# A change to a kernel

A Trainium2 kernel in raw Bass for eight cores. Each change is traced through the code before it is run; then its result is given, and at the end why.

## The inputs

From the reference program:

~~~python
D_MODEL = 1024
BATCH = 8
SEQ = 2048
DEPTH = 1
DEC_BATCH = 128
DEC_SEQ = 8
PAST_LEN = 16384
N_MEM = 256
GLA_HEADS = 4
GLA_DK = D_MODEL // 2 // GLA_HEADS
GLA_DV = D_MODEL // GLA_HEADS
GLA_QK = GLA_HEADS * GLA_DK
GLA_V = GLA_HEADS * GLA_DV
GLA_GATE_RANK = 16
GLA_TAU = 16.0
RET_HEADS = 4
RET_DK = D_MODEL // 2 // RET_HEADS
RET_DV = D_MODEL // RET_HEADS
RET_QK = RET_HEADS * RET_DK
RET_V = RET_HEADS * RET_DV
XA_HEADS = 4
XA_DH = D_MODEL // XA_HEADS
D_FF = 4 * D_MODEL
CHUNK = 64
ROPE_BASE = 10000.0
EPS = 1e-6
IN_WIDTHS = (GLA_QK, GLA_QK, GLA_V, GLA_V, GLA_GATE_RANK, RET_QK, RET_QK, RET_V, RET_V, D_MODEL, D_MODEL)
N_IN = 2 * GLA_QK + 2 * GLA_V + GLA_GATE_RANK + 2 * RET_QK + 2 * RET_V + 2 * D_MODEL
def setup_inputs(seed: int = 0) -> dict:
    key = jax.random.key(seed)
    ks = jax.random.split(key, 32)
    f32 = jnp.float32
    def w(k, shape, fan_in):
        return jax.random.normal(k, shape, f32) * (fan_in ** -0.5)
    def gain(k, shape):
        return 1.0 + 0.01 * jax.random.normal(k, shape, f32)
    return {
        "x_prompt": jax.random.normal(ks[0], (BATCH, SEQ, D_MODEL), f32),
        "x_sample": jax.random.normal(ks[1], (DEC_BATCH, DEC_SEQ, D_MODEL), f32),
        "state_gla": 0.1 * jax.random.normal(ks[2], (DEPTH, DEC_BATCH, GLA_HEADS, GLA_DK, GLA_DV), f32),
        "state_ret": 0.1 * jax.random.normal(ks[3], (DEPTH, DEC_BATCH, RET_HEADS, RET_DK, RET_DV), f32),
        "cache_mem_k": jax.random.normal(ks[4], (DEPTH, DEC_BATCH, N_MEM, XA_HEADS, XA_DH), f32),
        "cache_mem_v": jax.random.normal(ks[5], (DEPTH, DEC_BATCH, N_MEM, XA_HEADS, XA_DH), f32),
        "mem_prompt": jax.random.normal(ks[6], (BATCH, N_MEM, D_MODEL), f32),
        "w_in": w(ks[7], (DEPTH, D_MODEL, N_IN), D_MODEL),
        "w_gla_a2": w(ks[8], (DEPTH, GLA_GATE_RANK, GLA_QK), GLA_GATE_RANK),
        "b_gla_a": 0.01 * jax.random.normal(ks[9], (DEPTH, GLA_QK), f32),
        "g_gla_head": gain(ks[10], (DEPTH, GLA_HEADS, GLA_DV)),
        "g_ret_head": gain(ks[11], (DEPTH, RET_HEADS, RET_DV)),
        "w_mix_out": w(ks[12], (DEPTH, D_MODEL, D_MODEL), D_MODEL),
        "w_xq": w(ks[13], (DEPTH, D_MODEL, D_MODEL), D_MODEL),
        "w_xk": w(ks[14], (DEPTH, D_MODEL, D_MODEL), D_MODEL),
        "w_xv": w(ks[15], (DEPTH, D_MODEL, D_MODEL), D_MODEL),
        "w_xo": w(ks[16], (DEPTH, D_MODEL, D_MODEL), D_MODEL),
        "g_mem": gain(ks[17], (DEPTH, D_MODEL)),
        "w_up": w(ks[18], (DEPTH, D_MODEL, D_FF), D_MODEL),
        "w_down": w(ks[19], (DEPTH, D_FF, D_MODEL), D_FF),
        "g_pre_mix": gain(ks[20], (DEPTH, D_MODEL)),
        "g_post_mix": gain(ks[21], (DEPTH, D_MODEL)),
        "g_pre_xa": gain(ks[22], (DEPTH, D_MODEL)),
        "g_post_xa": gain(ks[23], (DEPTH, D_MODEL)),
        "g_pre_ffn": gain(ks[24], (DEPTH, D_MODEL)),
        "g_post_ffn": gain(ks[25], (DEPTH, D_MODEL)),
    }
~~~

## The kernel

This version passes the check below. Parts that the changes do not touch are left out, as marked.

~~~python
import numpy as np
from contextlib import ExitStack
import concourse.bass as bass
import concourse.mybir as mybir
from concourse.bass_utils import run_bass_kernel_spmd
F32 = mybir.dt.float32
BF16 = mybir.dt.bfloat16
AF = mybir.ActivationFunctionType
ALU = mybir.AluOpType
AX = mybir.AxisListType
D = 1024
EPS = 1e-6
# ... lines 13 to 46 left out
    def up(self, *key):
        self.n += 1
        self.at[key] = self.n
        return self.sem, 1
# ... lines 51 to 109 left out
def emit(nc, consts, known, book):
# ... lines 111 to 163 left out
    with ExitStack() as ph:
# ... lines 165 to 193 left out
        m.T = [ms([128, 512], F32) for _ in range(2)]
# ... lines 195 to 246 left out
        t2.p = [ms([128, 4, 256], BF16) for _ in range(2)]
        t2.KV += [ms([128, 2, D], BF16) for _ in range(NKV - 4)]
        t2.tmp = [ms([128, D], F32) for _ in range(2)]
        t2.xn = [ms([128, D], BF16) for _ in range(5)]
        t2.hf = [ms([128, 8, 128], BF16) for _ in range(2)]
        t2.gpost["g_post_xa"] = ms([128, D], F32)
        t2.mx = ms([128, 12], F32)
        t2.sm = ms([128, 12], F32)
        t2.rc = ms([128, 12], F32)
        t2.Zq = [ms([128, 8, 128], BF16) for _ in range(NZ)]
        t2.qTs = ms([128, 8, 128], BF16)
        t2.ps = ms([128, 4, 256], BF16)
        t2.pTs = ms([128, 8, 128], BF16)
        t2.junk = ms([128, D], BF16)
    t3 = Mem()
    with ExitStack() as ph:
        def ms(shape, dt):
            return sb(shape, dt, ph)
        UP0 = ms([128, 3, 8, 512], BF16)
        t3.hT = ms([128, 4, 8, 128], BF16)
        t3.DN = [ms([128, 4, D], BF16) for _ in range(5)]
        t3.uT = ms([128, 32, 512], BF16)
        t3.sq = [ms([128, 512], BF16) for _ in range(2)]
        t3.DN += [ms([128, 4, D], BF16) for _ in range(2)]
        t3.x = [ms([128, D], F32) for _ in range(3)]
        t3.tmp = [ms([128, D], F32) for _ in range(2)]
        t3.g = ms([128, D], F32)
        t3.junk = ms([128, D], BF16)
    def w_up_piece(f):
        if f < 3:
            return UP0[:, f, :, :]
        s, o = ((2, f - 3), (0, f - 5), (1, 0))[(f - 3) // 2]
        return W[:, s, 4 * o:4 * o + 4, :].rearrange("p k n -> p (k n)").rearrange("p (k n) -> p k n", n=512)
    def w_dn_piece(f):
        if f == 0:
            return W[:, 1, 4:8, :]
        return t3.DN[f - 1][:]
    phase = Phases(sig)
    ld_c = sig("ld_const"); ld_gp = sig("ld_premixrow"); ld_cb = sig("ld_constbf"); ld_x = [sig("ld_x%d" % i) for i in range(3)]
    ld_w = [sig("ld_wslot%d" % i) for i in range(3)]; ld_gain = {a: sig("ld_gain" + a) for a in "GR"}
    ld_S = [sig("ld_state%d" % q) for q in range(4)]; st_S = [sig("st_state%d" % q) for q in range(4)]
    st_m = [sig("st_merged%d" % i) for i in range(3)]; st_kv = [sig("st_memkv%d" % i) for i in range(2)]
    st_fin = {a: sig("st_finalstate" + a) for a in "GR"}
    p_nT = sig("p_normT"); p_c = sig("p_proj"); p_T = sig("p_qkT"); p_S = sig("p_scores")
    p_U = sig("p_update"); p_o = sig("p_out")
    a_sq = sig("a_sumsq"); a_gal = sig("a_gal"); a_z = sig("a_expz"); a_ln = sig("a_softplus")
    a_eb = sig("a_expcum"); a_gx = sig("a_expdecay"); a_T = sig("a_tanh"); a_v = sig("a_v")
    a_Sb = sig("a_statecast"); a_ss = sig("a_headsumsq"); a_fin = sig("a_finalstate")
    a_mk = sig("a_memkv"); a_hT = sig("a_hT"); a_qkT = sig("a_retqkT")
    d_0 = sig("d_init"); d_xn = sig("d_xn"); d_hT = sig("d_hT"); d_sc = sig("d_scan"); d_q = sig("d_q")
    d_k = sig("d_k"); d_rot = sig("d_rotparts"); d_T = sig("d_qkT"); d_AT = sig("d_AT"); d_P = sig("d_state")
    d_u = sig("d_gateprod"); d_w = sig("d_gate"); d_bn = sig("d_bnstats"); d_mA = sig("d_glaout")
    d_Zk = sig("d_maskedkeys"); d_on = sig("d_retout"); d_m = sig("d_merged")
    g_0 = sig("g_init"); g_rs = sig("g_rstd"); g_b = sig("g_midcum"); g_rot = sig("g_rot"); g_G = sig("g_gain")
    g_t = sig("g_step")
    ld_t = sig("ld_tailconst"); ld_m = [sig("ld_merged%d" % i) for i in range(3)]; ld_r = [sig("ld_resid%d" % i) for i in range(8)]
    st_x = [sig("st_resid%d" % i) for i in range(8)]; st_h = [sig("st_ffnin%d" % i) for i in range(2)]
    ld_kv = [sig("ld_kv%d" % i) for i in range(NKV)]; ld_xs = sig("ld_samplex"); st_xs = sig("st_samplex"); ld_v = sig("ld_promptv"); ld_up = [sig("ld_up%d" % i) for i in range(8)]
    ld_dn = [sig("ld_dn%d" % i) for i in range(8)]; ld_h = sig("ld_ffnin"); ld_x2 = [sig("ld_x2_%d" % i) for i in range(3)]
    st_y = [sig("st_y%d" % i) for i in range(3)]
    p_tr = sig("p_transposes"); p_mm = sig("p_tileout"); p_xq = sig("p_xq"); p_sc = sig("p_xscore"); p_pv = sig("p_xov")
    p_up = sig("p_up"); p_dn = sig("p_down")
    a_2 = sig("a_post"); a_xq = sig("a_xq"); a_ex = sig("a_xexp"); a_pv = sig("a_xov"); a_kT = sig("a_kT"); a_up = sig("a_square"); a_xn = sig("a_xn")
    d_2 = sig("d_post"); d_tr = sig("d_transposed"); d_xq = sig("d_xq"); d_mx = sig("d_max"); d_p = sig("d_probs"); d_pv = sig("d_xov")
    d_up = sig("d_up")
    g_2 = sig("g_rstd2"); g_x = sig("g_resid"); g_z = sig("g_maskq")
    def hT_done(n):
        return a_hT(n) if n % 2 else d_hT(n)
    def pl(c):
        return PLACE[c] % 4
    def drained(c):
        t = c[0]
        if t == "gal":
            return a_gal(c[1])
        if t == "z":
            return a_z(c[1], c[2])
        if t == "q":
            return d_q(c[1])
        if t == "k":
            return d_k(c[1])
# ... lines 327 to 333 stand in the diff
    def load_index(u):
        return 2 * u[0] + (u[1] == "R")
    def wslot(n):
        return W[:, n % 3, :, :]
    def is_core(u):
        return u is not None and u[1] in "GR"
    def before(u, kinds="GR"):
        i = UNITS.index(u) - 1
        while i >= 0 and UNITS[i][1] not in kinds:
            i -= 1
        return UNITS[i] if i >= 0 else None
    def before_same(u):
        i = UNITS.index(u) - 1
        while i >= 0 and not (UNITS[i][1] == u[1] and (UNITS[i][2] < 4) == (u[2] < 4)):
            i -= 1
        return UNITS[i] if i >= 0 else None
    def out_read(u, hf):
        if u[2] == 4:
            return d_on(u, 0) if u[1] == "R" else d_mA(u, 0)
        return d_on(u, 2 * hf + 1) if u[1] == "R" else d_mA(u, 2 * hf + 1)
    def state_read(u, hf):
        if u[2] == 4:
            return d_P(u, 13 if hf == 0 else 15)
        return d_P(u, 2 * hf + 1)
    SAMPLES = [u for u in UNITS if u[2] == 4]
    def gal_rows(j, n=17):
        p0 = 32 * (j % 4)
        return m.galT[p0:p0 + n, :]
    def gal_of(j, n):
        return gal_rows(j, n)[:, 0:512] if j < 4 else gal_rows(j, n)[:, 512:640]
    TILES = [(b, i) for b in range(5) for i in range(ntile(b))]
    ST = (4, 0)
    MORD = [ST] + TILES[:16]
    FORD = TILES[:15] + [ST, (3, 3)]
    SEQ_K = [(0, 1, 2), (3, 4, 5), (6, 7), ()]
    SEQ_V = [[(0, 1, 2), (3, 4, 5), (6, 7), ()], [(8, 9, 10), (11, 12, 13), (14, 15), ()]]
    def k_seqs(b, i):
        return [8 * b + j for j in SEQ_K[i]] if b < 2 else []
    def v_seqs(b, i):
        return SEQ_V[b - 2][i] if b >= 2 else ()
    def tn(t):
        return 4 * t[0] + t[1]
    def pe_chunk(pe, c):
        n = PLACE[c]
        b = n % 4
        if n >= 4:
            pe.wait_ge(*drained(CHUNKS[n - 4]))
        t = c[0]
        if t == "gal":
            c0, nt = BLK[c[1]]
            for k in range(8):
                mm = pe.matmul(out=bank(b)[0:16, 0:nt], lhsT=m.wga[:, k, :], rhs=m.hT[:, k, c0:c0 + nt], start=(k == 0), stop=(k == 7))
        elif t == "z":
            c0, nt = BLK[c[2]]
            h = c[1]
            mm = pe.matmul(out=bank(b)[:, 0:nt], lhsT=gal_rows(c[2])[:, 640 + h * 128:640 + (h + 1) * 128], rhs=gal_of(c[2], 17), start=True, stop=True)
        elif t == "mk":
            sl = wslot(8)
            for k in range(8):
                mm = pe.matmul(out=bank(b), lhsT=m.memT[:, k, c[2] * 128:(c[2] + 1) * 128], rhs=sl[:, k, c[3] * 512:(c[3] + 1) * 512], start=(k == 0), stop=(k == 7))
        else:
            u = c[1]
            sl = wslot(load_index(u))
            c0, nt = BLK[u[2]]
            def tok(i, off, w0, w):
                for k in range(8):
                    mm = pe.matmul(out=bank(b)[:, off:off + w], lhsT=m.hT[:, k, c0 + i * 128:c0 + (i + 1) * 128], rhs=sl[:, k, w0:w0 + w], start=(k == 0), stop=(k == 7))
                return mm
            def feat(off, w0):
                for k in range(8):
                    mm = pe.matmul(out=bank(b)[:, off:off + nt], lhsT=sl[:, k, w0:w0 + 128], rhs=m.hT[:, k, c0:c0 + nt], start=(k == 0), stop=(k == 7))
                return mm
            if t == "q":
                mm = feat(0, 0)
            elif t == "k":
                mm = feat(0, 128)
            elif t == "qk" and u[1] == "G":
                feat(0, 0)
                mm = feat(128, 128)
            elif t == "qk":
# ... lines 414 to 589 left out
    def expz(act, h, j):
# ... lines 591 to 594 left out
        act.activation(out=m.E[:, c0:c0 + nt], in_=bank(pl(("z", h, j)))[:, 0:nt], func=AF.Exp, scale=-1.0).then_inc(*a_z.up(h, j))
# ... lines 596 to 598 left out
    def decays(act, h):
# ... lines 600 to 603 left out
        act.activation(out=m.gx[:], in_=m.mg[:], func=AF.Exp, scale=-1.0 / 16).then_inc(*a_gx.up(h))
    def expcum(act, u):
        h, a, b = u
        c0, nt = BLK[b]
        act.wait_ge(*g_b(h, b))
        i = UNITS.index(u)
        prev = [v for v in UNITS[:i] if v[1] == "G"]
        if prev:
            act.wait_ge(*d_k(prev[-1], "kd") if prev[-1][2] == 4 else d_k(prev[-1]))
        if b == 0 and h:
            act.wait_ge(*a_fin(h - 1))
        act.activation(out=m.eb[:, 0:nt], in_=m.E[:, c0:c0 + nt], func=AF.Exp, scale=-1.0 / 16).then_inc(*a_eb.up(u, 0))
        if b == 4 and h:
            act.wait_ge(*d_P((h - 1, "G", 4), 15))
        act.activation(out=m.enb[:, 0:nt], in_=m.E[:, c0:c0 + nt], func=AF.Exp, scale=1.0 / 16).then_inc(*a_eb.up(u, 1))
        if b == 4:
            act.activation(out=m.s_ex[:], in_=m.s_rem[:], func=AF.Exp, scale=-1.0 / 16).then_inc(*a_eb.up(u, 2))
            act.activation(out=m.s_el[:], in_=m.E[:, c0:c0 + nt].rearrange("p (j c) -> p j c", c=8)[:, :, 7], func=AF.Exp, scale=-1.0 / 16).then_inc(*a_eb.up(u, 3))
    def act_period(act, u, w):
        def cast(i):
            h, a, b = w
            act.wait_ge(*d_P(w, i - 1))
            prev = before_same(w)
            if prev is not None:
                act.wait_ge(*p_o(prev, 1))
            sc = m.gx[:, 4 * b + i:4 * b + i + 1] if a == "G" else GAMMA[h] ** 128
            act.activation(out=m.Sb[a][:, i, :], in_=m.P[a][:], func=AF.Copy, scale=sc).then_inc(*a_Sb.up(w, i))
        def cast_next():
            h, a, b = w
            act.wait_ge(*d_P(w, 3))
            if b < 3:
                if not (h == 0 and b == 0):
                    act.wait_ge(*p_o(w, 0))
                sc = m.gx[:, 4 * b + 4:4 * b + 5] if a == "G" else GAMMA[h] ** 128
                act.activation(out=m.Sb[a][:, 0, :], in_=m.P[a][:], func=AF.Copy, scale=sc).then_inc(*a_Sb.up((h, a, b + 1), 0))
            elif a == "G":
                if h:
                    act.wait_ge(*st_fin["G"](h - 1))
                act.activation(out=m.fin[:], in_=m.P["G"][:], func=AF.Copy, scale=m.eb[:, 511:512]).then_inc(*a_fin.up(h))
        def sumsq(hf):
            act.wait_ge(*p_o(w, hf))
            prev = before_same(w)
            for i in (2 * hf, 2 * hf + 1):
                if prev is not None:
                    act.wait_ge(*g_rs(prev, hf))
                own_sq(w, i)
                act.activation(out=m.junk[:], in_=bank(6 + hf)[:, (i % 2) * 256:(i % 2) * 256 + 256], func=AF.Square, accum_out=ss[:, 20 + i:21 + i]).then_inc(*a_ss.up(w, i))
        def own_sq(v, i):
            n = SQS.index((v, i))
            if n:
                act.wait_ge(*a_ss(*SQS[n - 1]))
        def qkT():
            prev = before_same(w)
            act.wait_ge(*p_T(w))
            if prev is not None:
                act.wait_ge(*p_o(prev, 1))
            act.activation(out=m.qkT[:].rearrange("p i c -> p (i c)"), in_=bank16(4), func=AF.Copy).then_inc(*a_qkT.up(w))
        def cast_states(q):
            h, a, b = w
            act.wait_ge(*ld_S[q](w))
            i = SAMPLES.index(w)
            if q >= 2:
                act.wait_ge(*p_o(w, q - 2))
            elif i:
                act.wait_ge(*p_o(SAMPLES[i - 1], q + 2))
            act.activation(out=m.SB[q % 2][:], in_=m.S[q][:], func=AF.Copy, scale=1.0 if a == "G" else GAMMA[h] ** 8).then_inc(*a_Sb.up(w, q))
        def sumsq_s():
            prev = before_same(w)
            act.wait_ge(*p_o(w, 3))
            if prev is not None:
                act.wait_ge(*g_rs(prev, 0))
            own_sq(w, 0)
            act.activation(out=m.junk[:], in_=bank(6)[:, 0:256], func=AF.Square, accum_out=ss[:, 24:25]).then_inc(*a_ss.up(w, 0))
        def chunk(c):
            b = bank(pl(c))
            t = c[0]
            if t in ("q", "k", "qk"):
                return
            if t == "z":
                expz(act, c[1], c[2])
                return
            act.wait_ge(*p_c(*c))
            if t == "rA":
# ... lines 687 to 693 stand in the diff
                if prev is not None:
                    act.wait_ge(*p_o(prev, hf if u[2] < 4 else 3))
                    act.wait_ge(*p_U(prev, hf if u[2] < 4 else 7))
                kind = "s" if u[2] == 4 else "p"
                dst = m.s_v[:] if u[2] == 4 else m.v[u[1]][:, 2 * hf:2 * hf + 2, :].rearrange("p i v -> p (i v)")
                sc = 1.0 if u[1] == "G" else m.vsc[kind][:, u[0]:u[0] + 1]
                act.activation(out=dst, in_=b[:, 0:256] if u[2] == 4 else b, func=AF.Copy, scale=sc).then_inc(*a_v.up(u, hf))
            else:
                j = (2 * c[2] + c[3]) % 2
                if c[2]:
                    act.wait_ge(*st_kv[c[3]](c[1], 0))
                else:
                    act.wait_ge(*(a_eb((3, "G", 1), 1) if c[1] == "MK" else st_kv[c[3]]("MK", 1)))
                act.activation(out=m.kf[j], in_=b, func=AF.Copy).then_inc(*a_mk.up(*c[1:]))
        mine = []
        if w is not None and w[2] < 4:
            if w[1] == "R":
                qkT()
                mine = [lambda: cast(1), lambda: cast(2), lambda: cast(3), cast_next]
            else:
                mine = [lambda: cast(1), lambda: cast(2), lambda: cast(3), cast_next, lambda: sumsq(0), lambda: None, lambda: sumsq(1)]
        elif w is not None:
            cast_states(0)
            cast_states(1)
            mine = [lambda: cast_states(2), lambda: cast_states(3)]
            if w[1] == "G":
                mine += [lambda: None, lambda: None, lambda: None, lambda: None, sumsq_s]
        if u is not None:
            if u[1:] == ("R", 0) and u[0]:
                expcum(act, (u[0], "G", 4))
            if u[1] == "R" and u[2] in (1, 2):
                expcum(act, (u[0], "G", u[2] + 1))
            if u[1] == "R" and u[2] == 3 and u[0] < 3:
                softplus(act, u[0] + 1)
            for c in _chunks_of(u):
                chunk(c)
                if mine and c[0] in ("rA", "v", "mk"):
                    mine.pop(0)()
        while mine:
            mine.pop(0)()
        if u is not None:
            if u == FIRST:
                decays(act, 0)
                expcum(act, (0, "G", 0))
            if u == (0, "G", 0):
                expcum(act, (0, "G", 4))
            if u[1:] == ("G", 4):
                expcum(act, (u[0], "G", 1))
            if u[1:] == ("R", 3) and u[0] < 3:
                decays(act, u[0] + 1)
                expcum(act, (u[0] + 1, "G", 0))
    SQS = [(v, i) for v in UNITS if v[1] == "G" for i in range(ntile(v[2]))]
    tanh_order = [c[1:] for c in CHUNKS if c[0] == "rA"]
    def tanh_index(c):
        return tanh_order.index(c[1:])
    def dve_mixer(dve):
        dve.memset(m.galT[:, 0:640], 1.0).then_inc(*d_0.up("galT"))
        dve.memset(m.Zq[:], 0.0).then_inc(*d_0.up("Zq"))
        dve.wait_ge(*ld_gp("all"))
        for n in range(19):
            t = n
            if n == 17:
                dve.wait_ge(*ld_c("all"))
            dve.wait_ge(*g_rs("mix", n))
            if n >= 2:
                dve.wait_ge(*p_nT(n - 2))
            gain = m.gmem if t >= 17 else m.gpre[:]
            dve.scalar_tensor_tensor(out=m.xn[n % 2][:], in0=m.x[n % 3][:], scalar=rs[:, n:n + 1], in1=gain, op0=ALU.mult, op1=ALU.mult).then_inc(*d_xn.up(t))
            if n and (n - 1) % 2 == 0:
                hT_copy(dve, n - 1)
        hT_copy(dve, 18)
        for n, u in enumerate(UNITS):
            w = UNITS[n - 1] if n and is_core(UNITS[n - 1]) else None
            dve_period(dve, u, w)
        dve_period(dve, None, UNITS[-1])
    def hT_copy(eng, n):
        eng.wait_ge(*p_nT(n))
        dst = m.hT[:, :, n * 128:(n + 1) * 128] if n < 17 else m.memT[:, :, (n - 17) * 128:(n - 16) * 128]
        src = bank16(4 + n % 4).rearrange("p (k t) -> p k t", k=8)
        if n % 2:
            eng.activation(out=dst, in_=src, func=AF.Copy).then_inc(*a_hT.up(n))
        else:
            eng.tensor_copy(out=dst, in_=src).then_inc(*d_hT.up(n))
    def scans(dve, h, ts=range(17)):
        dve.wait_ge(*a_ln(h))
        for t in ts:
            x = m.E[:, t * 128:(t + 1) * 128]
            dve.tensor_tensor_scan(out=x, data0=m.first["p" if t < 16 else "s"][:], data1=x, initial=0.0, op0=ALU.mult, op1=ALU.add).then_inc(*d_sc.up(h, t))
    def dve_period(dve, u, w):
        h = u[0] if u is not None else None
        def zq():
            return bass.AP(m.Zq, 0, [[NSB * 128, 128], [128 + 8, NSB], [1, 8]])
        def seq(ap):
            return ap.rearrange("p (j c) -> p j c", j=NSB)
        def chunk_q(c):
            b = bank(pl(c))
            dve.wait_ge(*p_c(*c))
            prev = before_same(u)
            if c[0] == "q":
                dve.wait_ge(*a_eb(u, 0))
                if prev is not None:
                    dve.wait_ge(*p_o(prev, 1))
                dve.scalar_tensor_tensor(out=m.qe[:], in0=b, scalar=128.0 ** -0.5, in1=m.eb[:], op0=ALU.mult, op1=ALU.mult).then_inc(*d_q.up(u))
            elif c[0] == "k":
                dve.wait_ge(*a_eb(u, 1))
                dve.tensor_tensor(out=m.ke[:], in0=b, in1=m.enb[:], op=ALU.mult).then_inc(*d_k.up(u))
            elif u[1] == "G":
                dve.wait_ge(*a_eb(u, 2))
                i = SAMPLES.index(u)
                dve.wait_ge(*(p_o(SAMPLES[i - 1], 3) if i else d_0("Zq")))
                dve.scalar_tensor_tensor(out=zq(), in0=seq(b[:, 0:128]), scalar=128.0 ** -0.5, in1=seq(m.eb[:, 0:128]), op0=ALU.mult, op1=ALU.mult).then_inc(*d_q.up(u))
                dve.tensor_tensor(out=m.s_ke[:], in0=b[:, 128:256], in1=m.enb[:, 0:128], op=ALU.mult).then_inc(*d_k.up(u))
                dve.tensor_tensor(out=m.s_kd[:], in0=b[:, 128:256], in1=m.s_ex[:], op=ALU.mult).then_inc(*d_k.up(u, "kd"))
            else:
                hf = c[2]
                n = 2 if u[2] < 4 else 1
                t0 = 4 * u[2] + 2 * hf
                z = b[:, 0:256 * n].rearrange("p (i r d) -> p i r d", i=n, r=4)
                rots = rot_order.index((u, hf))
                if rots:
                    dve.wait_ge(*g_rot(*rot_order[rots - 1]))
                for j, (dst, tab) in enumerate(((m.ra, m.cos), (m.rb, m.sin))):
                    dve.tensor_tensor(out=dst[:, 0:n, :].rearrange("p i (r d) -> p i r d", r=4), in0=z,
                                      in1=tab[:, t0:t0 + n, :].unsqueeze(2).to_broadcast([128, n, 4, 64]), op=ALU.mult).then_inc(*d_rot.up(u, hf, j))
        def gate(c):
            i = c[2]
# ... lines 820 to 832 stand in the diff
                dve.wait_ge(*p_T(w))
                if prev is not None:
                    dve.wait_ge(*p_U(prev, 1))
                dve.tensor_copy(out=m.kT[:], in_=bank16(4)[:, 0:512]).then_inc(*d_T.up(w))
            elif w[1] == "G":
                dve.wait_ge(*p_T(w))
                masked_keys(bank16(4)[:, 0:128])
            elif w[2] == 4:
                dve.wait_ge(*p_T(w))
                dve.wait_ge(*p_o(SAMPLES[SAMPLES.index(w) - 1], 3))
                dve.tensor_copy(out=zq(), in_=seq(bank16(4)[:, 0:128])).then_inc(*d_T.up(w, "q"))
                dve.tensor_copy(out=m.s_kT[:], in_=bank16(4)[:, 128:256]).then_inc(*d_T.up(w, "k"))
                masked_keys(m.s_qk[:, 128:256])
        def masked_keys(src):
            i = SAMPLES.index(w)
            if i:
                dve.wait_ge(*p_U(SAMPLES[i - 1], 7))
            dve.tensor_tensor(out=m.Zk[:], in0=src.unsqueeze(1).to_broadcast([128, 4, 128]),
                              in1=m.ind4[:].unsqueeze(2).to_broadcast([128, 4, 128]), op=ALU.mult).then_inc(*d_Zk.up(w))
        def mask():
            prev = before_same(w)
            bk = bank(5)
            dve.wait_ge(*p_S(w))
            if w[2] == 4:
                if SAMPLES.index(w):
                    dve.wait_ge(*p_o(SAMPLES[SAMPLES.index(w) - 1], 3))
                dve.tensor_tensor(out=m.s_AT[:], in0=bk[:, 0:128], in1=m.caus["s"][:], op=ALU.mult).then_inc(*d_AT.up(w))
            else:
                if prev is not None:
                    dve.wait_ge(*p_o(prev, 1))
                dve.tensor_tensor(out=m.AT[w[1]][:], in0=bk.rearrange("p (i t) -> p i t", i=4),
                                  in1=m.caus["p"][:].unsqueeze(1).to_broadcast([128, 4, 128]), op=ALU.mult).then_inc(*d_AT.up(w))
        def state(hf):
            hw, a, b = w
            dve.wait_ge(*p_U(w, hf))
            for i in (2 * hf, 2 * hf + 1):
                U = bank(4 + hf)[:, (i % 2) * 256:(i % 2) * 256 + 256]
                P = m.P[a][:]
                if i:
                    dve.wait_ge(*a_Sb(w, i))
                    dve.wait_ge(*d_P(w, i - 1))
                if b == 0 and i == 0:
                    if hw:
                        dve.wait_ge(*(a_fin(hw - 1) if a == "G" else st_fin["R"](hw - 1)))
                    dve.tensor_copy(out=P, in_=U).then_inc(*d_P.up(w, i))
                else:
                    if i == 0:
                        dve.wait_ge(*a_Sb(w, 0))
                    sc = m.gx[:, 4 * b + i:4 * b + i + 1] if a == "G" else GAMMA[hw] ** 128
                    dve.scalar_tensor_tensor(out=P, in0=P, scalar=sc, in1=U, op0=ALU.mult, op1=ALU.add).then_inc(*d_P.up(w, i))
        def states_s(p):
            hw, a, b = w
            q = p // 2
            dve.wait_ge(*a_Sb(w, q))
            dve.wait_ge(*p_U(w, p))
            for j in (2 * p, 2 * p + 1):
                U = bank(4 + p % 2)[:, (j % 2) * 256:(j % 2) * 256 + 256]
                S = m.S[q][:, j % 4, :]
                sc = m.s_el[:, j:j + 1] if a == "G" else GAMMA[hw] ** 8
                dve.scalar_tensor_tensor(out=S, in0=S, scalar=sc, in1=U, op0=ALU.mult, op1=ALU.add).then_inc(*d_P.up(w, j))
        def stats(hf):
            hw, a, b = w
            prev = before_same(w)
            dve.wait_ge(*p_o(w, hf if b < 4 else 3))
            tiles = (2 * hf, 2 * hf + 1) if b < 4 else (0,)
            for i in tiles:
                po = bank(6 + hf)[:, (i % 2) * 256:(i % 2) * 256 + 256]
                x = m.bn[:, i, :] if b < 4 else m.s_bn[:]
                if prev is not None:
                    dve.wait_ge(*g_rs(prev, hf))
                dve.bn_stats(out=x[:, 0:6], in_=po).then_inc(*d_bn.up(w, i, 0))
            for i in tiles:
                x = m.bn[:, i, :] if b < 4 else m.s_bn[:]
                dve.wait_ge(*d_bn(w, i, 0))
                dve.bn_aggr(out=x[:, 6:8], in_=x[:, 0:6]).then_inc(*d_bn.up(w, i, 1))
            dve.wait_ge(*g_G(w, hf))
            for i in tiles:
                po = bank(6 + hf)[:, (i % 2) * 256:(i % 2) * 256 + 256]
                dst, G, x = (m.on[:, i, :], m.G["R"][:, i, :], m.bn[:, i, :]) if b < 4 else (m.s_on[:], m.s_G["R"][:], m.s_bn[:])
                dve.wait_ge(*d_bn(w, i, 1))
                dve.scalar_tensor_tensor(out=dst, in0=po, scalar=x[:, 6:7], in1=G, op0=ALU.subtract, op1=ALU.mult).then_inc(*d_on.up(w, i))
        def merge(w, hf):
# ... lines 915 to 919 left out
            for i in ((2 * hf, 2 * hf + 1) if b < 4 else (0,)):
                dst, on, mA, c = (m.mg16[:, i, :], m.on[:, i, :], m.mA[:, i, :], 28 + i) if b < 4 else (m.s_mg16[:], m.s_on[:], m.s_mA[:], 36)
                dve.wait_ge(*d_on(w, i))
                dve.wait_ge(*d_mA((hw, "G", b), i))
                dve.scalar_tensor_tensor(out=dst, in0=on, scalar=rs[:, c:c + 1], in1=mA, op0=ALU.mult, op1=ALU.add).then_inc(*d_m.up(w, i))
        def gla_out(hf):
# ... lines 926 to 929 left out
            for i in tiles:
                po = bank(6 + hf)[:, (i % 2) * 256:(i % 2) * 256 + 256]
                dst, G, c = (m.mA[:, i, :], m.G["G"][:, i, :], 20 + i) if b < 4 else (m.s_mA[:], m.s_G["G"][:], 24)
                dve.scalar_tensor_tensor(out=dst, in0=po, scalar=rs[:, c:c + 1], in1=G, op0=ALU.mult, op1=ALU.mult).then_inc(*d_mA.up(w, i))
# ... lines 934 to 1007 left out
    def rstd(pool, src, dst, scale, eps, done, key):
        n = src.shape[1]
        pool.tensor_scalar(out=src, in0=src, scalar1=scale, scalar2=eps, op0=ALU.mult, op1=ALU.add).then_inc(*g_t.up("var", *key))
        pool.wait_ge(*g_t("var", *key))
        pool.tensor_tensor(out=dst, in0=src, in1=half[:, 0:n], op=ALU.pow).then_inc(*done)
    def midcum(pool, h):
# ... lines 1014 to 1022 left out
        pool.tensor_tensor(out=m.mg[:, 1:16], in0=m.mg[:, 1:16], in1=Ep[:, 0:15, 127], op=ALU.add).then_inc(*g_b.up(h, "mg"))
# ... lines 1024 to 1035 left out
    def pool_period(pool, u, w):
        def rot(hf):
# ... lines 1038 to 1049 left out
            pool.tensor_tensor(out=q[:, :, :, 1, :], in0=B[:, :, 0], in1=A[:, :, 1], op=ALU.add).then_inc(*g_rot.up(u, hf))
        def gain(hf):
            h, a, b = u
            pool.wait_ge(*ld_gain[a](h))
            pool.wait_ge(*d_w(u, 2 * hf + 1 if b < 4 else 0))
            if b < 4:
                G = m.G[a][:, 2 * hf:2 * hf + 2, :]
                pool.tensor_tensor(out=G, in0=G, in1=m.gain[a][:].unsqueeze(1).to_broadcast([128, 2, 256]), op=ALU.mult).then_inc(*g_G.up(u, hf))
            else:
                G = m.s_G[a][:]
                pool.tensor_tensor(out=G, in0=G, in1=m.gain[a][:], op=ALU.mult).then_inc(*g_G.up(u, hf))
        def head_rstd(hf):
# ... lines 1062 to 1070 left out
            else:
# ... lines 1072 to 1078 left out
                pool.tensor_scalar(out=ss[:, r0:r0 + n], in0=x[:, :, 7], scalar1=16.0, scalar2=m.epsr[kind][:, h:h + 1], op0=ALU.mult, op1=ALU.add).then_inc(*g_t.up("var", w, hf))
# ... lines 1080 to 1108 left out
    def sp_mixer(sp):
# ... lines 1110 to 1112 left out
        def c(dst, src):
            sp.dma_start(out=dst, in_=src).then_inc(*ld_c.dma("all"))
# ... lines 1115 to 1470 left out
    def act_tail(act):
# ... lines 1472 to 1487 left out
        def xn(kind, t):
# ... lines 1489 to 1493 left out
            act.activation(out=t2.xn[k % 5][:], in_=xbuf(t)[:], func=AF.Copy, scale=rs[:, c:c + 1]).then_inc(*a_xn.up(kind, *t))
        def xq(b, c):
# ... lines 1496 to 1498 left out
            act.activation(out=t2.qT[:, c, :], in_=bank(4 + c % 2), func=AF.Copy, scale=1.0 / 16).then_inc(*a_xq.up(b, c))
# ... lines 1500 to 1517 left out
        def kt(j):
            dst = t2.KT if j < 0 else t2.KTs[j % 2]
# ... lines 1520 to 1522 left out
            act.activation(out=dst[:, 0:4, :].rearrange("p c m -> p (c m)"), in_=bank16(6 + TR_AT[("k", j, 0)] % 2), func=AF.Copy).then_inc(*a_kT.up(j))
# ... lines 1524 to 1538 left out
        act.activation(out=t2.qTs[:, 0:4, :], in_=bank(4).rearrange("p (c t) -> p c t", c=4), func=AF.Copy, scale=1.0 / 16).then_inc(*a_xq.up(4, 0))
# ... lines 1540 to 1601 left out
    def dve_tail(dve):
        def post(kind, t):
# ... lines 1604 to 1612 left out
            dve.scalar_tensor_tensor(out=t2.tmp[n % 2][:], in0=PSD[n % 2][:], scalar=rs[:, c:c + 1], in1=t2.gpost[gname][:], op0=ALU.mult, op1=ALU.mult).then_inc(*d_2.up("post", POST[kind], *t))
        def norm_t(kind, t):
# ... lines 1615 to 1618 left out
            if kind == "h":
                if i == 0 and 0 < b < 4:
                    dve.wait_ge(*p_xq(b - 1, 7))
                dst = t2.pT[:, :, 0:128] if t == ST else t2.hT[:, :, i * 128:(i + 1) * 128]
                gname = "g_pre_xa"
            else:
# ... lines 1625 to 1627 left out
                dst = t2.hf[n % 2][:]
                gname = "g_pre_ffn"
            dve.tensor_tensor(out=dst, in0=src, in1=gcol[gname][:].unsqueeze(2).to_broadcast([128, 8, 128]), op=ALU.mult).then_inc(*d_tr.up(*k))
# ... lines 1631 to 1653 left out
        def probs(b, i):
# ... lines 1655 to 1662 left out
            for h in range(4):
                dve.tensor_scalar(out=p[:, h, :], in0=p[:, h, :], scalar1=t2.rc[:, c0 + h:c0 + h + 1], scalar2=None, op0=ALU.mult).then_inc(*d_p.up(b, i, h))
        def probs_t(b, i):
# ... lines 1666 to 1669 left out
            dst = t2.pTs[:] if b == 4 else t2.pT[:, :, i * 128:(i + 1) * 128]
            dve.tensor_copy(out=dst, in_=bank16(6 + TR_AT[k] % 2).rearrange("p (c t) -> p c t", c=8)).then_inc(*d_tr.up(*k))
        def kt(j):
            dst = t2.KT if j < 0 else t2.KTs[j % 2]
# ... lines 1674 to 1676 left out
            dve.tensor_copy(out=dst[:, 4:8, :].rearrange("p c m -> p (c m)"), in_=bank16(6 + TR_AT[("k", j, 1)] % 2)).then_inc(*d_tr.up("k", j, 1))
# ... lines 1678 to 1693 left out
        dve.tensor_scalar(out=t2.qTs[:, 4:8, :], in0=bank(5).rearrange("p (c t) -> p c t", c=4), scalar1=1.0 / 16, scalar2=None, op0=ALU.mult).then_inc(*d_xq.up(4, 1))
        for t in (t1, t2_, t3_):
            norm_t("h", t)
        for b in range(4):
            for c in range(1, 8, 2):
# ... lines 1699 to 1701 left out
                dve.tensor_scalar(out=t2.qT[:, c, :], in0=bank(4 + c % 2), scalar1=1.0 / 16, scalar2=None, op0=ALU.mult).then_inc(*d_xq.up(b, c))
# ... lines 1703 to 1753 left out
    def pool_tail(pool):
# ... lines 1755 to 1760 left out
        def add(kind, t):
# ... lines 1762 to 1766 left out
            pool.tensor_tensor(out=x, in0=x, in1=t2.tmp[n % 2][:], op=ALU.add).then_inc(*g_x.up(kind, *t))
        def tiles(kind, ts, after):
            rstd_of("out", kind, ts[0])
            for n, t in enumerate(ts):
                add(kind, t)
# ... lines 1772 to 1822 left out
    FB = [(0, 4), (4, 4), (8, 3), (11, 3), (14, 3)]
    FS = [4 * p + r for p in (3, 4, 5, 6, 0, 1, 2, 7) for r in range(4)]
    def load_h(sp, b):
        if b:
            sp.wait_ge(*p_up(b - 1, FS[31]))
        n0, T = FB[b]
        for i in range(T):
# ... lines 1830 to 1839 left out
    def up_pe(pe, b, r):
        n0, T = FB[b]
# ... lines 1842 to 1847 left out
        for k in range(8):
            mm = pe.matmul(out=bank(up_bank(b, r))[:, 0:128 * T].rearrange("p (i t) -> p i t", i=T), lhsT=w[:, k, (f % 4) * 128:(f % 4) * 128 + 128],
                           rhs=t3.hT[:, 0:T, k, :], start=(k == 0), stop=(k == 7))
        mm.then_inc(*p_up.up(b, f))
    def up_act(act, b, r):
        n0, T = FB[b]
# ... lines 1854 to 1859 left out
        act.activation(out=t3.sq[r % 2][:, 0:128 * T], in_=bank(up_bank(b, r))[:, 0:128 * T], func=AF.Square).then_inc(*a_up.up(b, f))
    def up_dve(dve, b, r):
        n0, T = FB[b]
# ... lines 1863 to 1866 left out
        dve.scalar_tensor_tensor(out=t3.uT[:, f, 0:128 * T], in0=bank(up_bank(b, r))[:, 0:128 * T], scalar=0.0, in1=t3.sq[r % 2][:, 0:128 * T],
                                 op0=ALU.is_gt, op1=ALU.mult).then_inc(*d_up.up(b, f))
# ... lines 1869 to 1906 left out
    def pe_ffn(pe):
# ... lines 1908 to 1910 left out
        for b in range(5):
            n0, T = FB[b]
            nt = 128 * T
# ... lines 1914 to 1929 left out
            for i in range(2 if b == 0 else 0, T):
# ... lines 1931 to 1940 left out
    def act_ffn(act):
        n = 0
        for b in range(5):
            n0, T = FB[b]
            nt = 128 * T
            for r in range(EARLY if b == 0 else 0, 32):
                up_act(act, b, r)
            for i in range(T):
# ... lines 1949 to 1953 left out
    def dve_ffn(dve):
        n = 0
        dve.wait_ge(*ld_t("ffn"))
        for b in range(5):
            n0, T = FB[b]
            nt = 128 * T
            for r in range(EARLY if b == 0 else 0, 32):
                up_dve(dve, b, r)
            for i in range(T):
# ... lines 1963 to 1965 left out
                dve.scalar_tensor_tensor(out=t3.tmp[n % 2][:], in0=PSD[2 + n % 2][:], scalar=rs[:, n:n + 1], in1=t3.g[:], op0=ALU.mult, op1=ALU.mult).then_inc(*d_2.up("ffn", n))
                n += 1
    def pool_ffn(pool):
# ... lines 1969 to 1971 left out
        for n in range(17):
# ... lines 1973 to 1976 left out
            pool.tensor_tensor(out=t3.x[n % 3][:], in0=t3.x[n % 3][:], in1=t3.tmp[n % 2][:], op=ALU.add).then_inc(*g_x.up("ffn", n))
    def sp_ffn(sp):
# ... lines 1979 to 1989 left out
        for b in range(5):
            if b < 4:
                load_h(sp, b + 1)
            n0, T = FB[b]
            for n in range(n0, n0 + T):
# ... lines 1995 to 2036 left out
def kernel(x_prompt, x_sample, state_gla, state_ret, cache_mem_k, cache_mem_v, mem_prompt,
# ... lines 2038 to 2063 left out
    shared = {
# ... lines 2065 to 2069 left out
        "g_post_mix": f(g_post_mix)[0].reshape(1, D), "g_pre_xa": np.ascontiguousarray(f(g_pre_xa)[0].reshape(8, 128).T),
        "g_post_xa": f(g_post_xa)[0].reshape(1, D), "g_pre_ffn": np.ascontiguousarray(f(g_pre_ffn)[0].reshape(8, 128).T),
# ... lines 2072 to 2087 left out
    R = res.results
# ... lines 2089 to 2098 left out
~~~

## The check

Each version is built for the chip and then run in the instruction-level simulator with its race detector on. The run must end, and the outputs must be finite and agree with the reference within bounds. A version can fail by a data race, a semaphore race, a deadlock, NaN or inf, wrong values, a read of memory that it has not written, or a refusal by the build. The simulator fills memory that was never written with NaN and refuses most reads of bytes that still belong to an earlier tile. The race detector takes semaphore waits and drains, with what follows from them, as order. Queue order serves between TensorE's matmuls and transposes, except in the row-tile case below; on another engine it does not order a compute instruction's write after an earlier compute instruction's read, whatever the distance. It also counts as data races, when nothing orders them, two engines on one PSUM bank and 32-partition quadrant, reads included; two matmuls from different row tiles of one tiling mode into one bank and quadrant; and two Pool instructions in which different Q7 cores both read or both write the same 16 partitions, the cores being counted from each operand's start partition. A wait on an engine's compute instruction covers its earlier compute instructions. Most reads of SBUF or PSUM bytes last written under another tensor's name are refused, padding included.

## Change 1, to the kernel above

~~~diff
--- before.py
+++ after.py
@@ -327,7 +327,7 @@
         if t == "qk":
             return d_rot(c[1], c[2], 1) if c[1][1] == "R" else d_k(c[1], "kd")
         if t == "rA":
-            return d_u(c[1], c[2])
+            return d_w(c[1], c[2])
         if t == "v":
             return a_v(c[1], c[2])
         return a_mk(*c[1:])
@@ -687,7 +687,8 @@
                 j = tanh_index(c)
                 if j >= 2:
                     act.wait_ge(*d_w(*tanh_order[j - 2]))
-                act.activation(out=m.T[j % 2][:], in_=b, func=AF.Tanh, scale=0.5).then_inc(*a_T.up(*c[1:]))
+                act.activation(out=m.T[j % 2][:, 0:256], in_=b[:, 0:256], func=AF.Tanh, scale=0.5).then_inc(*a_T.up(*c[1:], 0))
+                act.activation(out=b[:, 256:512], in_=b[:, 256:512], func=AF.Tanh, scale=0.5).then_inc(*a_T.up(*c[1:], 1))
             elif t == "v":
                 hf = c[2]
                 prev = before_same(u)
@@ -820,13 +821,14 @@
             b = bank(pl(c))
             j = tanh_index(c)
             dst = m.s_G[u[1]][:] if u[2] == 4 else m.G[u[1]][:, i, :]
-            dve.wait_ge(*a_T(u, i))
+            dve.wait_ge(*a_T(u, i, 0))
             prev = before_same(u)
             if prev is not None:
                 dve.wait_ge(*(d_on(prev, i) if u[1] == "R" else d_mA(prev, i)))
             dve.scalar_tensor_tensor(out=dst, in0=m.T[j % 2][:, 0:256], scalar=1.0, in1=b[:, 0:256], op0=ALU.add, op1=ALU.mult).then_inc(*d_u.up(u, i))
             dve.wait_ge(*d_u(u, i))
-            dve.scalar_tensor_tensor(out=dst, in0=m.T[j % 2][:, 256:512], scalar=1.0, in1=dst, op0=ALU.add, op1=ALU.mult).then_inc(*d_w.up(u, i))
+            dve.wait_ge(*a_T(u, i, 1))
+            dve.scalar_tensor_tensor(out=dst, in0=b[:, 256:512], scalar=1.0, in1=dst, op0=ALU.add, op1=ALU.mult).then_inc(*d_w.up(u, i))
         def turn():
             prev = before_same(w)
             if w[1] == "G" and w[2] < 4:
~~~

### Trace

1. The hunks in order.
 - `drained`: for a "rA" chunk the release of its PSUM bank moves from `d_u(c[1], c[2])` to `d_w(c[1], c[2])`.
 - ACT, "rA" branch: one tanh over `b` into `m.T[j % 2][:]` becomes two. Columns 0:256 go to `m.T[j % 2][:, 0:256]`, and columns 256:512 go in place into the PSUM bank. The keys of `a_T` gain a last index 0 or 1.
 - DVE `gate`: the first wait becomes `a_T(u, i, 0)`, a wait on `a_T(u, i, 1)` is added before the second product, and that product reads `b[:, 256:512]` in place of `m.T[j % 2][:, 256:512]`.

2. Is the bank released late enough? The matmul for place n >= 4 runs `pe.wait_ge(*drained(CHUNKS[n - 4]))`, on the same bank since `b = n % 4`. The last access to the bank is now the second product, which increments `d_w`. That product follows `d_u` and both tanh halves by waits, so PE is held behind every reader and writer. Moving to `d_w` is needed and sufficient here.

3. Are the keys consistent? `up(self, *key)` stores `self.at[key] = self.n` and increments by 1. `c[1:]` is (u, i), so the stored keys are (u, i, 0) and (u, i, 1). The waits name exactly those. The first rA gives values 1 and 2, the second 3 and 4; before the change they were 1 and 2. Increments come from ACT alone, in queue order. No other use of `a_T` is printed.

4. Are the operands legal? ACT writes fp32 to PSUM, a 4-byte dtype, which the Trainium skill's PSUM page allows. For the second product, `in0` is PSUM and `in1=dst` is SBUF, so there is one PSUM tensor input. For the first, `in0` is `m.T` in SBUF and `in1` is PSUM, again one. The tanh writes each element at the address it read, with fp32 of 256 columns on both sides.

5. Are values and slots right? The original computes (T_lo + 1) * b_lo, then times (T_hi + 1); the new code gives the same from T_hi in PSUM. `m.T[j % 2][:, 256:512]` is now neither written nor read in the printed lines. Reuse of `m.T` slot j waits on `d_w(*tanh_order[j - 2])`, after the first product. For j = 0 and 1 there is no wait and no earlier user; j = 2 waits on j = 0, and the last index behaves likewise.

6. Does anything order the first product against the second tanh? Take the first rA tile of u = (0, "G", 0), in bank b of 0..3. ACT issues tanh 0, then tanh 1, which reads and writes `b[:, 256:512]` over 128 partitions. DVE runs `dve.wait_ge(*a_T(u, i, 0))`, a wait for tanh 0, and then reads `in1=b[:, 0:256]` over the same 128 partitions. The wait for part 1 stands after that product, following `dve.wait_ge(*d_u(u, i))`. ACT's tanh 1 waits on nothing from DVE. The two accesses are on disjoint columns, but share a bank and all four quadrants. The skill's PSUM page says every pairing of two engines on one bank and quadrant collides, disjoint columns included.

7. Could another wait cover tanh 1? `d_on(prev, i)` or `d_mA(prev, i)` concerns an earlier unit, and for the first G unit `prev` is None. A DVE wait on a later ACT instruction would cover it, for example `a_Sb(w, ...)` from a cast popped after the chunk. Where no core unit stands before a unit, `w` is None in the DVE period and such casts do not exist. The G chunks q and k wait on `a_eb`, and `expcum` for (0, "G", 0) is issued at the end of the `FIRST` period, ahead of this chunk's tanh if that period is the earlier one. The call order inside `dve_period` is left out, but the printed `gate` supplies no cover, and its own wait for part 1 comes too late.

8. A middle tile, such as a second rA of a unit, has the same shape in `gate`: wait for part 0, then a DVE read of the bank. The sample tile with i = 0 is the same.

9. Weighing. The release, keys, legality and values all hold. What remains is the unordered pair in one bank: ACT's in-place tanh and DVE's first product. It is unordered on any timing, and at run time DVE is released just as ACT starts part 1. The forecast is a PSUM bank conflict reported as a data race, before any output is compared.

Verdict before the run: it fails with a data race (chance of passing: 4 in 100).

### Result

The version failed with a data race.

~~~text
PsumBankConflict: PSUM bank conflict (core 0): DVE READ(ps0) and the earlier Activation WRITE(ps0) both use PSUM bank 0, partitions 0-31, and nothing orders them: the earlier instruction is Activation instruction #41 and engine DVE is only synchronized with Activation instructions through #40.
Prior Instruction I-13056 : ACT Activation out=[dt.float32@ps0_set+256:[[1024, 128], [1, 256]]] in=[dt.float32@ps0_set+256:[[1024, 128], [1, 256]], 0, 0.5, 0] func=ActivationFunctionType.Tanh  update:S[a_tanh]++1
Current Instruction I-15982 : DVE TensorScalarPtr out=[dt.float32@t45_set:[[1024, 128], [1, 256]]] in=[dt.float32@t42_set:[[512, 128], [1, 256]], 1, dt.float32@ps0_set:[[1024, 128], [1, 256]]] op0=AluOpType.add reverse0=False op1=AluOpType.mult reverse1=False apply_transpose=False is_tensor_scalar_addr=False is_scalar_tensor_tensor=True is_tensor_tensor_scan=False negate_second_output=False  update:S[d_gateprod]++1
~~~

## Trying a fix

Step 6 found it: Activation #41 is the in-place tanh on `ps0` columns 256:512, and DVE, synchronized through #40, reads columns 0:256 for `d_gateprod`. The early wait on `a_T(u, i, 0)` is the fault; the first product must wait for part 1, which covers part 0.

~~~diff
--- before.py
+++ after.py
@@ -822,5 +822,5 @@
             j = tanh_index(c)
             dst = m.s_G[u[1]][:] if u[2] == 4 else m.G[u[1]][:, i, :]
-            dve.wait_ge(*a_T(u, i, 0))
+            dve.wait_ge(*a_T(u, i, 1))
             prev = before_same(u)
             if prev is not None:
@@ -828,5 +828,4 @@
             dve.scalar_tensor_tensor(out=dst, in0=m.T[j % 2][:, 0:256], scalar=1.0, in1=b[:, 0:256], op0=ALU.add, op1=ALU.mult).then_inc(*d_u.up(u, i))
             dve.wait_ge(*d_u(u, i))
-            dve.wait_ge(*a_T(u, i, 1))
             dve.scalar_tensor_tensor(out=dst, in0=b[:, 256:512], scalar=1.0, in1=dst, op0=ALU.add, op1=ALU.mult).then_inc(*d_w.up(u, i))
         def turn():
~~~

With part 1 awaited first, both tanh halves end before DVE touches the bank, and PE stays behind `d_w`. The second tanh still lands in PSUM. No deadlock arises, since neither tanh of a chunk waits on that chunk's products; slot reuse of `m.T` still waits on `d_w`. The remaining risk is a left-out line that uses the bank or `d_u` as a release and that the first report hid. Chance of passing: 92 in 100.

The patched version passed the check.

The run confirms that waiting for part 1 before the first product orders the pair and that nothing else in the check fails; the patched version was not run on a chip. The patch cures the fault. It keeps the in-place tanh in PSUM and gives up overlap of the second tanh with the first product, which sharing a bank forbids.

## Why change 1 failed

The rule that decides the case is in the check's text and in the Trainium skill's PSUM page: two engines may not use one PSUM bank and 32-partition quadrant together, whichever columns they touch. Before the change a single tanh made the only ACT access to the chunk's bank, and `gate` waited for it before either product.

A chip would be harmed where the two overlap: the PSUM page reports `PSUM_COLLISION`, mostly wrong data for a colliding reader, and mostly dropped ScalarE writes, though a write that collides only with a read landed intact (not run for this kernel).

The trace in hindsight. The forecast was right, and step 6 decided it.

The keys of step 3 and the single PSUM tensor input per product of step 4 recount correctly. Step 2's release on `d_w` and step 4's in-place PSUM write are supported by the patched version, which keeps both and passes.

Step 7 rested partly on left-out lines, the call order in `dve_period`, and said so; the message settles that no other wait covered this pair. Step 9's "on any timing" concerns the missing order; whether the two accesses would overlap in every run on a chip was not tested.

To carry over. When one engine's PSUM instruction is split, check that each part that reads or writes the bank is ordered by waits, one way or the other, against every access of another engine to the same bank and quadrant, whichever columns they use.
